# A change to a kernel

A Trainium2 kernel in Tile. Each change is traced through the code before it is run; then its result is given, and at the end why.

## The inputs

From the reference program:

~~~python
D_MODEL = 1024
BATCH = 1
SEQ = 512
DEPTH = 2
MLA_HEADS = 8
MLA_NOPE = 64
MLA_ROPE = 32
MLA_V = 64
MLA_Q_RANK = 768
MLA_KV_RANK = 256
DSA_HEADS = 4
DSA_DIM = 64
IDX_HEADS = 8
IDX_DIM = 32
DSA_TOPK_MAX = 256
RET_HEADS = 4
RET_DK = 64
RET_DV = 64
RET_CHUNK = 128
D_FF = 4 * D_MODEL
ROPE_THETA = 10000.0
EPS = 1e-6
Q_BLOCK = 128
MIX_WIDTH = MLA_HEADS * MLA_V + DSA_HEADS * DSA_DIM + RET_HEADS * RET_DV
MLA_COLS = (MLA_Q_RANK, MLA_KV_RANK, MLA_ROPE)
DSA_COLS = (DSA_HEADS * DSA_DIM, DSA_DIM, DSA_DIM, IDX_HEADS * IDX_DIM, IDX_DIM, IDX_HEADS)
RET_COLS = (RET_HEADS * RET_DK, RET_HEADS * RET_DK, RET_HEADS * RET_DV, RET_HEADS * RET_DV)
SPLITS = MLA_COLS + DSA_COLS + RET_COLS
IN_WIDTH = sum(SPLITS)
kernel_name = 'hymba_mla_dsa_retention_block'
_drawn_inputs = setup_inputs
def setup_inputs(seed: int = 0) -> dict:
    key = jax.random.key(seed)
    ks = jax.random.split(key, 16)
    def nrm(k, shape, scale):
        return jax.random.normal(k, shape, jnp.float32) * scale
    def gain(k, shape):
        return 1.0 + 0.05 * jax.random.normal(k, shape, jnp.float32)
    return {
        'x': nrm(ks[0], (BATCH, SEQ, D_MODEL), 1.0),
        'g_mix': gain(ks[1], (DEPTH, D_MODEL)),
        'w_in': nrm(ks[2], (DEPTH, D_MODEL, IN_WIDTH), D_MODEL ** -0.5),
        'g_q': gain(ks[3], (DEPTH, MLA_Q_RANK)),
        'w_uq': nrm(ks[4], (DEPTH, MLA_Q_RANK, MLA_HEADS * (MLA_NOPE + MLA_ROPE)), MLA_Q_RANK ** -0.5),
        'g_kv': gain(ks[5], (DEPTH, MLA_KV_RANK)),
        'w_ukv': nrm(ks[6], (DEPTH, MLA_KV_RANK, MLA_HEADS * (MLA_NOPE + MLA_V)), MLA_KV_RANK ** -0.5),
        'g_ret': gain(ks[7], (DEPTH, RET_HEADS * RET_DV)),
        'w_out': nrm(ks[8], (DEPTH, MIX_WIDTH, D_MODEL), MIX_WIDTH ** -0.5),
        'g_mlp': gain(ks[9], (DEPTH, D_MODEL)),
        'w_ff1': nrm(ks[10], (DEPTH, D_MODEL, D_FF), D_MODEL ** -0.5),
        'w_ff2': nrm(ks[11], (DEPTH, D_FF, D_MODEL), D_FF ** -0.5),
        'g_final': gain(ks[12], (D_MODEL,)),
    }
def setup_inputs(seed=0):
    import zlib
    import numpy as np
    out = dict(_drawn_inputs(seed))
    spreads = {}
    factors = {'g_q': 8.0, 'g_kv': 3.972, 'g_ret': 2.814}
    for name, (base, spread) in spreads.items():
        noise = np.random.default_rng([zlib.crc32(name.encode()), seed]).standard_normal(out[name].shape)
        drawn = base * np.exp(spread * noise) if base else spread * noise
        out[name] = __import__('jax').numpy.asarray(drawn.astype(out[name].dtype))
    for name, factor in factors.items():
        out[name] = (out[name] * factor).astype(out[name].dtype)
    return out
~~~

## The kernel

This version passes the check below. Parts that the changes do not touch are left out, as marked.

~~~python
from collections import deque
from contextlib import nullcontext
import numpy as np
import concourse.bass as bass
import concourse.tile as tile
from concourse import mybir
from concourse._compat import with_exitstack
F32 = mybir.dt.float32
FR = mybir.dt.float32r
BF = mybir.dt.bfloat16
AF = mybir.ActivationFunctionType
ALU = mybir.AluOpType
AX = mybir.AxisListType
P = 128
T = 512
NB = 4
DEPTH = 2
KD = 8
KP = 16
EPS = 1e-6
LAG = 4
GB = 13
TABB = 2
PB = 6
WB = 4
WRB = 4
OPT_O = 2
WARM = 14
E_ADD = 'v'
RD = 'dd'
NFULL = 6
NPE1 = 3
NPE2 = 7
NEMIT = 4
H0 = 'ap'
L0 = 'v'
W2K = 2
SQ = 'aavaavaa'
OPT_X = 0
OPT_T = 0
E_SS = 'p'
E_ROT = 'pv'
E_RCP = "v"
E_MSK = 'p'
OPT_D = 1
OPT_S = 0
OPT_R = 0
MHI = 'aaap'
MLO = 'vp'
ORDER = 'qi0 rg0 qi1 tk ix1 ix2 F rq0 ix3 rk0 rq1 r1 t2 r1 r1 t3 rk1 t4 rg1 aq1 r1 r1 aq0 F t2 t2 F F F F F t2 F F kv0 kv1 F F t1 F F r2 cq0 t2 t2 r1 r1 cq1 r4 kvf kvc t2 cq2 cq3 t5 r7 cq4 t1 t4 r16 t4 t2 cq5 r12 F F r6 r12 t1 F r2 v0 r16 r14 F r14 r9 cqf r2 t4 mk F t2 r1 r2 cqc r2 r2 r3 F t1 r11 rr0 t1 t4 t4 q0 r4 k1 t5 F k0 t2 r4 F t2 r2 q1 t4 r6 t4 r2 F t10 t10 t3 t4 m0 r2 r6 t2 r5 m1 r3 r2 r1 t3 t2 t5 a0 a1 t2 k2 t4 t4 dm t7 t4 r10 r1 t9 rr1 r1 t7 t3 r2 t4 a2 q2 a3 q3 t3 r3 m2 r7 t6 r10 r2 d2 t5 d3 d0 t15 d1 k3 t4 t2 r2 t2 t1 t3 m3 v1 a4 t8 t1 a6 F t3 r2 t4 t59 t2 r1 t6 r2 a7 r2 t3 t1 t3 a5 t2 t3 F r1 F r3 r2 r10 F r2 F'
PRI = {'fin': 0, 'w': 99, 'e': 59, 't': -225, 'rope': 0, 'split': 133, 'q': -16, 'qm': 0, 'rr': 0, 'v': 5, 'k': 0, 'att': 0, 'pv': 0, 'done': -70, 'ret': -44, 'st': 65, 'x': 0, 'tab': -20, 'cq': 0, 'tok': 15, 'idx': 0, 'dm': 8, 'rg': 0, 'km': 0, 'qi': 0, 'aq': 0}
TOPK = 128
NEG = -1e30
GONE = -3e38
IDX_SCALE = (8 ** -0.5) * (32 ** -0.5)
A_SCALE = 96 ** -0.5
B_SCALE = 64 ** -0.5
G_MIX, G_MLP, G_Q, G_KV, G_RET, G_LAYER = 0, 8, 16, 22, 24, 26
G_FIN = DEPTH * G_LAYER
T_64, T_32, T_M, T_RQ, T_RK = 0, 1, 2, 3, 5
@with_exitstack
def trunk_kernel(ctx, tc, xT, gains, win, wtk, wuq, wukv, wout, wff1, wff2, tabs, cf, cb, outT):
    nc = tc.nc
    PS = bass.MemoryType.PSUM
    one = ctx.enter_context(tc.tile_pool(name="one", bufs=1))
    sb = ctx.enter_context(tc.tile_pool(name="sb", bufs=1))
    pp = ctx.enter_context(tc.tile_pool(name="pp", bufs=1, space=PS))
    dp = ctx.enter_context(tc.tile_pool(name="dp", bufs=1, space=bass.MemoryType.DRAM))
    xd = [dp.tile([P, T], F32, name=f"xd{k}") for k in range(KD)]
    count = {"n": 0, "w": 0}
    def hp(k):
        return tc.high_priority(PRI[k]) if PRI[k] else nullcontext()
    def nm(s):
        count["n"] += 1
        return f"{s}_{count['n']}"
    def S(tag, bufs, shape=None, dt=F32):
        return sb.tile(shape or [P, T], dt, tag=tag, bufs=bufs, name=nm(tag))
    def g_(dt=F32, shape=None):
        return S("g", GB, shape, dt)
    spare = []
    def pair(tag, bufs, dt=FR):
        t = S(tag, bufs, [P, 2, T], dt)
        return t[:, 0], t[:, 1]
    def x_():
        if not spare:
            spare.extend(pair("x", 4, F32))
        return spare.pop(0)
    def x2():
        return pair("x", 4)
    def u2():
        return pair("u", 8)
    def qk_():
        return S("qk", 8, [P, 2, T], FR)
    def p_():
        return S("p", PB, [P, 2, T], FR)
    def v_(shape, dt=FR):
        return S("v", 2, shape, dt)
    weights_spare = []
    def pf_():
        if not weights_spare:
            t = S("p", PB, [P, 2, T])
            weights_spare.extend((t[:, 0], t[:, 1]))
        return weights_spare.pop(0)
    def tiny(w, tag="tiny", bufs=8, dt=F32):
        return sb.tile([P, w], dt, tag=tag, bufs=bufs, name=nm(tag))
    def mm_ps():
        return pp.tile([P, T], F32, tag="mm", bufs=3, name=nm("mm"))
    def sc_ps():
        return pp.tile([P, T], F32, tag="sc", bufs=3, name=nm("sc"))
    def o_ps():
        return pp.tile([P, T], F32, tag="o", bufs=2, name=nm("o"))
    def R(ap):
        return ap.bitcast(F32)
    def tt(eng, op, out, a, b):
        (nc.vector if eng == "v" else nc.gpsimd).tensor_tensor(out, a, b, op=op)
    def mm(out, lhsT, rhs, start, stop):
        return nc.tensor.matmul(out, lhsT, rhs, start=start, stop=stop)
    def mm3(out, ah, al, bh, bl, start, stop):
        mm(out, ah, bh, start, False)
        mm(out, ah, bl, False, False)
        return mm(out, al, bh, False, stop)
# ... lines 122 to 125 left out
        ps = sc_ps()
        nc.tensor.matmul(ps, warm[:, :P], warm, start=True, stop=True)
    gn = one.tile([P, G_FIN + 8], F32, name="gn")
# ... lines 129 to 138 left out
    cft = one.tile([P, 512], F32, name="cft")
    nc.sync.dma_start(cft, cf)
    ident, m01, blk = cft[:, 0:128], cft[:, 128:384], cft[:, 384:512]
    cbt = one.tile([P, 512], BF, name="cbt")
# ... lines 143 to 146 left out
    ones = one.tile([P, 1], F32, name="ones")
    nc.gpsimd.memset(ones, 1.0)
    epst = one.tile([P, 1], F32, name="epst")
    nc.gpsimd.memset(epst, EPS)
    def gcol(i):
        return gn[:, i : i + 1]
    mode = {"hi": "a", "lo": "v"}
    def copy_fr(out, src, eng):
        if eng == "a":
            return nc.scalar.activation(out, src, AF.Copy)
        if eng == "p":
            return nc.gpsimd.tensor_scalar(out, src, 1.0, 1.0, op0=ALU.mult, op1=ALU.mult)
        return nc.vector.tensor_copy(out, src)
    def wchunk(src, width, parts=2):
        with hp("w"):
            raw = S("wr", WRB, [P, 1024])[:, :width]
            nc.sync.dma_start(raw, src)
            return wsplit(raw, width, parts)
    def wsplit(raw, width, parts):
        res = []
        w = width // parts
        for c in range(parts):
            hi, lo = S("wh", WB, None, FR)[:, :w], S("wl", WB, None, FR)[:, :w]
            rc = raw[:, c * w : (c + 1) * w]
            n = count["w"]
# ... lines 172 to 181 left out
    def product(ch, kk, acts, cols=slice(0, T), out=None):
        out = mm_ps() if out is None else out
        per = len(kk) // len(ch)
        for j, k in enumerate(kk):
            ah, al = acts[k]
            h, l = ch[j // per]
            js = slice(j % per * P, j % per * P + P)
            order[j] = mm3(out[:, cols], h[:, js], l[:, js], ah[:, cols], al[:, cols], j == 0, j == len(kk) - 1)
        return out
    def gemm(wsrc, kk, acts, raw=None):
        parts = 2 if len(kk) > 2 else 1
        ch = wchunk(wsrc, len(kk) * P, parts) if raw is None else wsplit(raw, len(kk) * P, parts)
        return product(ch, kk, acts)
    def split(src, hi, lo, eng="a"):
        copy_fr(hi, src, eng)
        nc.vector.tensor_sub(lo, src, R(hi))
    def newton(y, v):
        a = tiny(y.shape[1])
        nc.vector.tensor_mul(a, y, y)
        nc.vector.scalar_tensor_tensor(a, a, -0.5, v, op0=ALU.mult, op1=ALU.mult)
        nc.vector.scalar_tensor_tensor(y, a, 1.5, y, op0=ALU.add, op1=ALU.mult)
    def rstd(ps, dim, r2=None):
        w = ps.shape[1]
        v, y = tiny(w), tiny(w)
        if r2 is None:
            nc.scalar.activation(y, ps, AF.Ln, scale=1.0 / dim, bias=epst)
            nc.vector.tensor_scalar(v, ps, 1.0 / dim, EPS, op0=ALU.mult, op1=ALU.add)
        else:
            nc.vector.scalar_tensor_tensor(v, ps, 1.0 / dim, r2, op0=ALU.mult, op1=ALU.mult)
            nc.scalar.activation(y, v, AF.Ln, bias=epst)
            nc.vector.tensor_scalar(v, v, EPS, None, op0=ALU.add)
        nc.scalar.activation(y, y, AF.Exp, scale=-0.5)
        newton(y, v)
        return y
    def stats(ss, dim, r2=None):
        with hp("st"):
            ps = sc_ps()
            for b in range(NB):
                mm(ps[:, b : b + 1], ss[:, b * P : (b + 1) * P], ones, True, True)
            return rstd(ps[:, :4], dim, r2)
    def bcast(y, out):
        with hp("st"):
            ps = sc_ps()
            for b in range(NB):
                nc.tensor.transpose(ps[:, b * P : (b + 1) * P], y[:, b : b + 1].to_broadcast([P, P]), ident)
            nc.scalar.activation(out, ps, AF.Copy)
    def sumsq_add(ss, src, first, last=False):
        if first:
            nc.scalar.activation(ss, src, AF.Square)
        else:
            s = g_()
            nc.scalar.activation(s, src, AF.Square)
            tt("v" if OPT_S and last else E_SS, ALU.add, ss, ss, s)
    order = {}
    def after(key):
        return tc.issue_after(order[key].ins) if key in order else nullcontext()
    def make_u(xk, gc):
        uh, ul = u2()
        order["uh"] = nc.scalar.activation(uh, xk, AF.Copy, scale=gc)
        order["ul"] = nc.vector.scalar_tensor_tensor(ul, xk, gc, R(uh), op0=ALU.mult, op1=ALU.subtract)
        return uh, ul
    def table(i):
        with hp("tab"):
            t = S("tab", TABB, [P, 2, T])
            with after("aug") if OPT_T else nullcontext():
                nc.sync.dma_start(t, tabs[i])
            return t[:, 0], t[:, 1]
    def zz_():
        return S("p", PB, [P, 2, T], F32)
    def rope(zz, tab, swaps):
        with hp("rope"):
            z, zs = zz[:, 0], zz[:, 1]
            ct, st = tab
            for dst, src in swaps:
                nc.sync.dma_start(zs[dst], z[src])
            tt(E_ROT[0], ALU.mult, z, z, ct)
            tt(E_ROT[1], ALU.mult, zs, zs, st)
            tt(E_ADD, ALU.add, z, z, zs)
            return z
# ... lines 261 to 269 left out
    def push(f):
        pend.append(f)
        while len(pend) > LAG:
            pend.popleft()()
    def flush():
        while pend:
            pend.popleft()()
    def pv_step(key, i, terms, done):
        with hp("pv"):
            q0 = P * min(i, 2)
            if len(terms) == 1:
                if i == 0:
                    pvs[key] = o_ps()
                o = pvs[key]
                nc.tensor.matmul(o[:, q0:], *terms[0], start=i == 0, stop=i == NB - 1, skip_group_check=True)
                if i == NB - 1:
                    done(o)
                return
# ... lines 288 to 290 left out
            for n, (v, p) in enumerate(terms):
                mm(o[:, q0:], v, p, i + n == 0, False)
            if i == NB - 1:
                mm(o, *tail, False, True)
                done(o)
    def recip(y, s):
        nc.scalar.activation(y, s, AF.Ln)
        nc.scalar.activation(y, y, AF.Exp, scale=-1.0)
        tt(E_RCP, ALU.mult, s, s, y)
    ws = [[dp.tile([P, 2, 2, T], F32, name=f"ws{l}_{j}") for j in range(KP // 2)] for l in range(DEPTH)]
    early, late = slice(256, 512), slice(0, 256)
    def half_squares(xv, n, cols):
        t = [g_(F32, [P, 2, 256]) for _ in range(2)]
        for i in range(2):
            nc.scalar.activation(t[i], xv[2 * n + i][:, :, cols], AF.Square)
        nc.vector.tensor_add(t[0], t[0], t[1])
        return t[0]
    def half_stats(sums):
        with hp("st"):
            ps = sc_ps()
            for n, s in enumerate(sums):
                for m in range(2):
                    for b in range(2):
                        nc.tensor.matmul(ps[:, b : b + 1], s[:, m, b * P : (b + 1) * P], ones,
                                         start=n + m + b == 0, stop=n + m == 2, skip_group_check=True)
            return rstd(ps[:, :2], 1024)
    def half_bcast(y, ps):
        for b in range(2):
            nc.tensor.transpose(ps[:, b * P : (b + 1) * P], y[:, b : b + 1].to_broadcast([P, P]), ident)
    class NextLayer:
        def __init__(self, g0):
            self.g0 = g0
            self.u = self.rtok = self.rb = None
        def tile(self, xv, q, m, cols):
            if self.u is None:
                self.u = [u2() for _ in range(KD)]
                self.rtok, self.rb = tiny(4, "rtok", 2), g_()
            k = 2 * q + m
            uh, ul = self.u[k]
            gc = gcol(self.g0 + G_MIX + k)
            src = xv[q][:, m, cols]
            nc.scalar.activation(uh[:, cols], src, AF.Copy, scale=gc)
            nc.vector.scalar_tensor_tensor(ul[:, cols], src, gc, R(uh[:, cols]), op0=ALU.mult, op1=ALU.subtract)
        def finish(self, xv, cols, sums):
            y = half_stats(sums)
            b0 = cols.start // P
            nc.vector.tensor_copy(self.rtok[:, b0 : b0 + 2], y)
            with hp("st"):
                ps = sc_ps()[:, :256]
                half_bcast(y, ps)
                nc.scalar.activation(self.rb[:, cols], ps, AF.Copy)
    class Output:
        def tile(self, xv, q, m, cols):
            pass
        def finish(self, xv, cols, sums):
            y = half_stats(sums)
            rb = sc_ps()[:, :256]
            half_bcast(y, rb)
            for q in range(4):
                t = g_(F32, [P, 2, 256])
                for m in range(2):
                    nc.vector.scalar_tensor_tensor(t[:, m], xv[q][:, m, cols], gcol(G_FIN + 2 * q + m), rb,
                                                   op0=ALU.mult, op1=ALU.mult)
                    (nc.sync if m == 0 else nc.scalar).dma_start(outT[2 * q + m][:, cols], t[:, m])
    def mlp(l, xv, u, rb, nxt):
        act = []
        def up(f):
            if f % 2 == 0:
                tag = (("qk", 8), ("p", PB), ("tab", TABB))[0 if f < 16 else 1 if f < 28 else 2]
                act.append(S(*tag, [P, 2, T]))
            ps = gemm(wff1[l, f], k8, u)
            r = g_()
            nc.vector.scalar_tensor_tensor(r, ps, 0.0, rb, op0=ALU.max, op1=ALU.mult)
            nc.scalar.activation(act[f // 2][:, f % 2], r, AF.Square)
        def prep_first(i):
            with hp("w"):
# ... lines 367 to 369 left out
                a, b = ([w[:, :T], w[:, T:]] for w in t)
                d, sm = g_(), S("sm", 1, [P, 2, T])
                nc.vector.tensor_sub(d, a[0], b[1])
                for h, w in enumerate((a, b)):
                    nc.vector.tensor_add(sm[:, h], w[0], w[1])
                nc.sync.dma_start(ws[l][i // 2][:, :, i % 2], sm)
                nc.vector.tensor_add(t[0], t[0], t[1])
                w = v_([P, 2, 3, T])
                nc.scalar.activation(w[:, 0, 1:], t[0].rearrange("p (h n) -> p h n", h=2), AF.Copy)
                nc.vector.tensor_sub(w[:, 1, 1:], t[0].rearrange("p (h n) -> p h n", h=2), R(w[:, 0, 1:]))
# ... lines 380 to 387 left out
            nc.vector.tensor_sub(c[:, 1, :256], c[:, 0, :256], c[:, 1, :256])
            h1, h2, l2 = g_(FR, two), g_(FR, two), g_(FR, two)
            nc.scalar.activation(h1[:, 0], f1[:, 0], AF.Copy)
            nc.vector.tensor_sub(h1[:, 1], f1[:, 0], R(h1[:, 0]))
# ... lines 392 to 395 left out
        held = {}
        stock, turn = [], [0]
        def slot():
            n = turn[0] % 32
            turn[0] += 1
            if n in (28, 29, 30, 31):
                return g_(FR)
            if n % 20 < 8:
                return S("wh" if n % 2 == 0 else "wl", WB, None, FR)
            if not stock:
                t = v_([P, 6, T])
                stock.extend(t[:, j] for j in range(6))
            return stock.pop(0)
        def split_act(i, cols):
            h, o = (slot().rearrange("p (m n) -> p m n", m=2) for _ in range(2))
            c = act[i][:, :, cols]
            nc.scalar.activation(h, c, AF.Copy)
            nc.vector.tensor_sub(o, c, R(h))
            held[i] = h, o
        def operand(i, e):
            return tuple(t[:, e] for t in held[i])
        def weights(j, what, alloc):
            t = S("wr", WRB, [P, 2, T])
            with hp("w"):
                if what in ("a11", "a22"):
                    s = what == "a22"
                    nc.sync.dma_start(t, wff2[l, 2 * j : 2 * j + 2, s][:, :, T * s : T * s + T].rearrange("k p n -> p k n"))
                else:
                    nc.sync.dma_start(t, ws[l][j][:, what == "s2"])
                wh, wl = alloc(), alloc()
                nc.scalar.activation(wh, t, AF.Copy)
                nc.vector.tensor_sub(wl, t, R(wh))
            return [(wh[:, e], wl[:, e]) for e in range(2)]
        def in_u():
            return S("u", 8, [P, 2, T], FR)
        def in_qk():
            return S("qk", 8, [P, 2, T], FR)
        def mul(outs, w, f, i, ms=range(4)):
            (wh, wl), (fh, fl) = w, f
            for m in ms:
                for n, (a, b) in enumerate(((wh, fh), (wh, fl), (wl, fh))):
                    nc.tensor.matmul(outs[m][0], a[:, m * P : m * P + P], b, start=i == 0 and outs[m][1] and n == 0,
                                     stop=i == KP - 1 and n == 2, skip_group_check=True)
        def both(outs, j, what, alloc, e):
            w = weights(j, what, alloc)
            for n in range(2):
                mul(outs, w[n], operand(2 * j + n, e), 2 * j + n)
        def packed(banks):
            return [(banks[m // 2][:, m % 2 * 256 : m % 2 * 256 + 256], m % 2 == 0) for m in range(4)]
        def evac(banks, *targets):
            with hp("e"):
                for q in range(2):
                    for blk, cols, sign in targets:
                        o = xv[2 * q + blk][:, :, cols]
                        b = banks[q].rearrange("p (m n) -> p m n", m=2)
                        (nc.vector.tensor_add if sign > 0 else nc.vector.tensor_sub)(o, o, b)
        first = {}
        forms = {}
        def mul_first(i):
            for b, (wh, wl, fh, fl) in zip("167", forms.pop(i)):
                mul(packed(first[b]), (wh, wl), (fh, fl), i)
        for f in range(4 * KD):
            up(f)
            if f % 2:
                i = f // 2
                forms[i] = prep_first(i)
                if i == 0:
                    first.update({"1": [sc_ps(), sc_ps()], "6": [sc_ps(), o_ps()], "7": [o_ps(), mm_ps()]})
                elif i < KP - 1:
                    mul_first(i - 1)
# ... lines 466 to 469 left out
        mul_first(KP - 2)
        homes = [S("sm", 1, [P, 2, T], FR), S("wr", WRB, [P, 2, T], FR)]
        both(o3, 0, "a11", lambda: homes.pop(0), 0)
        mul_first(KP - 1)
# ... lines 474 to 511 left out
        for j in range(4, 8):
            w4[j] = weights(j, "a22", in_qk)
            if j == 5:
                for q in range(4):
                    for m in range(2):
                        nxt.tile(xv, q, m, early)
# ... lines 518 to 522 left out
        for m in range(4):
# ... lines 524 to 529 left out
            for blk in range(2):
                nxt.tile(xv, m // 2 * 2 + blk, m % 2, late)
# ... lines 532 to 535 left out
    for l in range(DEPTH):
        G0 = l * G_LAYER
        mode.update(hi=MHI, lo=MLO)
        begun, ready = {}, {}
        if l == 0:
# ... lines 541 to 550 left out
            for k in range(KD):
                h, w = ch[k // 4]
                js = slice(k % 4 * P, k % 4 * P + P)
                mm3(out, h[:, js], w[:, js], *u[k], k == 0, k == KD - 1)
                for b in range(NB):
                    nc.tensor.matmul(sums[:, b : b + 1], squares[k][:, b * P : (b + 1) * P], ones,
                                     start=k + b == 0, stop=k == KD - 1, skip_group_check=True)
# ... lines 558 to 560 left out
            with hp("st"), after("wh"), after("wl"):
                y = rstd(sums[:, :NB], 1024)
            nc.vector.tensor_copy(rtok, y)
            rb = g_()
# ... lines 565 to 571 left out
        def win_tile(n):
            if l == 0 and n in begun:
                return begun[n]
            if n in begun:
                ch, out = begun[n]
                return product(ch, k8, u, late, out)
            if n in ready:
                return product(ready[n], k8, u)
            return gemm(win[l, n], k8, u)
        def scaled(ps, z):
            with hp("e"):
                nc.vector.tensor_mul(z[:, 0] if len(z.shape) == 3 else z, ps, rb)
            return z
        z = rope(scaled(win_tile(0), zz_()), table(T_M), mixed)
        kmh, kml, kmd = S("km", 3, None, FR), S("km", 3, None, FR), S("km", 3, None, FR)
        split(z, kmh, kml)
        nc.sync.dma_start(R(kmd[0:64]), R(kmh[0:64]))
        nc.sync.dma_start(R(kmd[64:128]), R(kml[0:64]))
        kst = g_(FR, [96, T])
        nc.sync.dma_start(R(kst[0:32]), R(kmh[96:128]))
        nc.sync.dma_start(R(kst[32:64]), R(kmh[96:128]))
        nc.sync.dma_start(R(kst[64:96]), R(kml[96:128]))
        nc.gpsimd.memset(R(kmh[96:97]), -1.0)
        tab = table(T_32)
        qst = {}
        def qi_tile(t):
            z = rope(scaled(win_tile(1 + t), zz_()), tab, half)
            qh, ql = g_(FR), g_(FR)
            split(z, qh, ql)
            if not qst:
                qst["s"] = v_([96, 2, 4, 384])
            s = qst["s"][:, t]
            nc.sync.dma_start(R(s[0:32]), R(qh[:, P:]))
            nc.sync.dma_start(R(s[32:64]), R(ql[:, P:]))
            nc.sync.dma_start(R(s[64:96]), R(qh[:, P:]))
            qst[t] = s
        vt = []
        wtoks = []
        def token_tiles():
            vall = v_([P, 4 * T])
            vd = S("vd", 1, [P, NB, P])
            vr = vall.rearrange("p (b h s d) -> p b h s d", b=NB, h=4, s=2)
            vt.extend((vd, None, vall.rearrange("p (b h d) -> p b h d", b=NB, h=4)))
            nc.gpsimd.memset(vd[:, :, 0:64], 1.0)
            wtok = tiny(32, "wtok", 1)
            wtoks.append(wtok)
            tps = [mm_ps(), mm_ps(), o_ps(), o_ps()]
            for c in range(3):
                nk = min(3, KD - 3 * c)
                for j, (h_, l_) in enumerate(wchunk(wtk[l, c][:, : nk * 328], nk * 328, nk)):
                    k = 3 * c + j
                    ah, al = u[k]
                    for b in range(NB):
                        bs = slice(b * P, (b + 1) * P)
                        mm3(tps[b][:, :328], ah[:, bs], al[:, bs], h_, l_, k == 0, k == KD - 1)
            for b in range(NB):
                o = tps[b]
                z = g_()
# ... lines 630 to 638 left out
                split(zv, vr[:, b, :, 0], vr[:, b, :, 1])
        mix = [(None, None)] * 8
        fill_top, fill_ret = deque(), deque()
        maskadd = [cq256, None, None, None]
        accs = [None] * NB
        def index_scores(j):
            n = P * (j + 1)
# ... lines 646 to 658 left out
        def top_round(j):
            with hp("t"):
                m8 = tiny(8, "m8", 6)
                nc.vector.max(m8, accs[j])
                nc.vector.match_replace(out=accs[j], in_to_replace=m8, in_values=accs[j], imm_value=GONE)
        def top_mask(j):
            ma = S(f"ma{j}", 1, [P, P * (j + 1)], BF)
            nc.vector.tensor_scalar(ma, accs[j], -2e38, NEG, op0=ALU.is_gt, op1=ALU.mult)
            maskadd[j] = ma
        for _ in range(TOPK // 8):
            for j in range(1, NB):
                fill_top.append((top_round, j))
        for j in range(1, NB):
            fill_top.append((top_mask, j))
        def filler(n_top, n_ret):
            for q, n in ((fill_top, n_top), (fill_ret, n_ret)):
                for _ in range(n):
                    if q:
                        f, *a = q.popleft()
                        f(*a)
# ... lines 679 to 681 left out
        def rq_tile(pr, base, tb):
            z = rope(scaled(win_tile(base + pr), zz_()), table(tb + pr), odd)
            a = qk_()
            lows = (x_() if base == 3 else g_()).bitcast(FR)
            if RD[base == 3] == "d":
                hi = g_(FR)
                split(z, hi, lows)
                for e in range(2):
# ... lines 690 to 702 left out
        def ret_score(pr, e, i):
            (rq, rql), (rk, _) = rqk[3, pr], rqk[5, pr]
            rows = slice(64 * e, 64 * e + 64)
            q0 = P * min(i, 2)
            n = T - q0
            ps = sc_ps()[:, :n]
            ks = slice(i * P, (i + 1) * P)
            mm(ps, rk[:, e, ks], rq[:, e, q0:], True, False)
            mm(ps, rk[rows, e, ks], rql[rows, q0:], False, True)
            pt = p_()[:, :, :n]
            ph, pl = pt[:, 0], pt[:, 1]
# ... lines 714 to 719 left out
        def ret_done(pr, e, o):
            with hp("ret"):
# ... lines 722 to 745 left out
                split(rt, mh, ml)
                mix[6 + pr] = (mh, ml)
        dq = {}
        def aq_tile(t):
            with hp("aq"):
                a = (qk_(), qk_())
                dq[t] = a
                nc.gpsimd.memset(R(a[1][64:96]), 0.0)
                z = rope(scaled(win_tile(9 + t), zz_()), table(T_64), half)
                qh, ql = g_(FR), g_(FR)
                split(z, qh, ql)
                nc.sync.dma_start(R(a[0][0:64]), R(qh))
                nc.sync.dma_start(R(a[0][64:128]), R(qh))
                nc.sync.dma_start(R(a[1][0:64]), R(ql))
# ... lines 760 to 771 left out
                sgs[pr] = sg
        class LowRank:
            def __init__(self, n0, cnt, gc, dim):
                self.n0, self.cnt, self.gc, self.dim = n0, cnt, gc, dim
                self.raws = {}
                self.s2 = None
            def tile(self, t):
                if t == 0:
                    self.s2 = S("ss", 1)
                ps = win_tile(self.n0 + t)
                z = x_()
                nc.scalar.activation(z, ps, AF.Copy)
                sumsq_add(self.s2, z, t == 0, t == self.cnt - 1)
                self.raws[t] = z
            def direct(self, t, alloc):
                if t == 0:
                    self.s2 = S("ss", 1)
                ps = win_tile(self.n0 + t)
                h_, l_ = alloc()
                gc = gcol(self.gc + t)
                with hp("cq"):
                    nc.scalar.activation(h_, ps, AF.Copy, scale=gc)
                    nc.vector.scalar_tensor_tensor(l_, ps, gc, R(h_), op0=ALU.mult, op1=ALU.subtract)
                sumsq_add(self.s2, ps, t == 0, t == self.cnt - 1)
                return h_, l_
            def factor(self):
                r2 = tiny(4)
                nc.vector.tensor_mul(r2, rtok, rtok)
                y = stats(self.s2, self.dim, r2)
                f = tiny(4)
                nc.vector.tensor_mul(f, y, rtok)
                self.fb = g_()
                bcast(f, self.fb)
            def convert(self, alloc):
                res = []
                for t in range(self.cnt):
                    z = self.raws[t]
                    nc.vector.scalar_tensor_tensor(z, z, gcol(self.gc + t), self.fb, op0=ALU.mult, op1=ALU.mult)
                    h_, l_ = alloc(FR), alloc(FR)
                    split(z, h_, l_, "a")
                    res.append((h_, l_))
                return res
        for pr in range(2):
            for e in range(2):
                for i in range(NB):
                    fill_ret.append((ret_score, pr, e, i))
        kv = LowRank(11, 2, G0 + G_KV, 256)
        cq = LowRank(13, 6, G0 + G_Q, 768)
        kvn, uq = [], []
        aug = [96, 32]
        rrow = [slice(64, 96), slice(0, 32)]
        krows = [slice(0, 97), slice(0, 128)]
        prow = [slice(0, 96), slice(0, 128)]
        mk = []
        mq = {}
        def mla_keys():
            mk.extend((qk_(), qk_()) for _ in range(2))
            for e in range(2):
                if e:
                    nc.gpsimd.memset(R(mk[e][0][32:64]), 0.0)
                    nc.gpsimd.memset(R(mk[e][1][32:64]), 0.0)
                nc.gpsimd.memset(R(mk[e][0][aug[e] : aug[e] + 1]), -1.0)
                for i, km in enumerate((kmh, kml)):
                    for pr in range(2):
                        nc.sync.dma_start(R(mk[e][i][rrow[e], pr]), R(km[64:96]))
        vv = {}
        wk = {}
        def round_v(rd):
            with hp("v"):
                v = v_([P, NB, 2, 192], F32)
                for pr in range(2):
                    nc.gpsimd.memset(v[:, :, pr, 64:128], 1.0)
                vv[rd] = v
                ((wkh, wkl),) = wchunk(wukv[l, rd][:, 512:], 512, 1)
                for b in range(NB):
                    ps = mm_ps()[:, :256]
                    for k in range(2):
                        ah, al = kvn[k]
                        vs = slice(k * 256, 256 + k * 256)
                        mm3(ps, ah[:, b * P : (b + 1) * P], al[:, b * P : (b + 1) * P], wkh[:, vs], wkl[:, vs],
                            k == 0, k == 1)
                    dst = v[:, b].rearrange("p r (e d) -> p r e d", e=3)[:, :, 0:3:2]
                    nc.scalar.activation(dst, ps.rearrange("p (r e d) -> p r e d", r=2, e=2), AF.Copy)
        def round_rope(rd):
            with hp("rr"):
                zz = zz_()
                ps = gemm(wuq[l, 4 + rd], range(6), uq)
                nc.vector.tensor_mul(zz[:, 0], ps, cq.fb)
                z = rope(zz, table(T_32), half)
                rh, rl = g_(FR), g_(FR)
                split(z, rh, rl)
                wk[rd] = (rh, rl)
        def pair_k(gp):
            with hp("k"):
                rd, pr = divmod(gp, 2)
                psk = gemm(wukv[l, rd][:, pr * 256 : pr * 256 + 256], range(2), kvn)
                for e in range(2):
                    rows = slice(64 * e, 64 * e + 64)
                    split(psk[rows], mk[e][0][rows, pr], mk[e][1][rows, pr])
        def pair_q(gp):
            with hp("q"):
                rd, pr = divmod(gp, 2)
                ps = gemm(wuq[l, gp], range(6), uq)
                psq = g_()
                with hp("e"):
                    nc.vector.tensor_mul(psq, ps, cq.fb)
                for e in range(2):
                    mq[gp, e] = q = u2()
                    for i in range(2):
                        if e:
                            nc.gpsimd.memset(R(q[i][32:64]), 0.0)
                        nc.sync.dma_start(R(q[i][rrow[e]]), R(wk[rd][i][2 * pr + e : 128 : 4]))
                for e in range(2):
                    rows = slice(64 * e, 64 * e + 64)
                    q = mq[gp, e]
                    split(psq[rows], q[0][rows], q[1][rows])
        def pair_max(gp):
            with hp("qm"):
                rd, pr = divmod(gp, 2)
                mtp = tiny(8)
                for e in range(2):
                    q = mq[gp, e]
                    kr = prow[e]
                    ps = sc_ps()
                    for j in range(2):
                        o = ps[:, 256 * j : 256 * j + 256]
                        mm(o, q[0][kr, j * P : (j + 1) * P], mk[e][0][kr, pr, :256], True, False)
                        if j == 0:
                            mm(o, idb, cq256, False, True)
                        else:
                            mm(o[:, P:], idb, cq256[:, :P], False, True)
                    nc.vector.tensor_reduce(mtp[:, 4 * e : 4 * e + 2],
                                            ps.rearrange("p (j k) -> p j k", j=2), axis=AX.X, op=ALU.max)
                    for j in (2, 3):
                        n = P * (j + 1)
                        ps = sc_ps()[:, :n]
                        mm(ps, q[0][kr, j * P : (j + 1) * P], mk[e][0][kr, pr, :n], True, False)
                        mm(ps[:, j * P :], idb, cq256[:, :P], False, True)
                        nc.vector.tensor_reduce(mtp[:, 4 * e + j : 4 * e + j + 1], ps, axis=AX.X, op=ALU.max)
                ps = sc_ps()
                nc.tensor.transpose(ps[0:8, 0:P], mtp, ident)
                mr = sb.tile([16, P], FR, tag="mr", bufs=2, name=nm("mr"))
                nc.scalar.activation(mr[0:8], ps[0:8, 0:P], AF.Copy)
                for e in range(2):
                    order["aug"] = nc.sync.dma_start(R(mq[gp, e][0][aug[e] : aug[e] + 1]), R(mr[4 * e : 4 * e + 4]))
        oss = {}
        def pair_done(gp, e, o):
            with hp("done"):
                rows = slice(64 * e, 64 * e + 64)
                if e == 0:
                    oss[gp] = g_()
                    if OPT_O:
                        oss[gp, "v"] = g_()
                s = oss[gp]
                nc.scalar.activation(s[rows], o[64 - 64 * e : 128 - 64 * e], AF.Copy)
                if OPT_O:
                    nc.scalar.activation(oss[gp, "v"][rows], o[rows], AF.Copy)
                else:
                    oss[gp, e] = o
                if e == 0:
                    return
                y = g_()
                recip(y, s)
                if OPT_O:
                    (nc.gpsimd if OPT_O == 1 else nc.vector).tensor_mul(y, oss[gp, "v"], y)
                else:
                    for e in range(2):
                        rows = slice(64 * e, 64 * e + 64)
                        nc.vector.tensor_mul(y[rows], oss[gp, e][rows], y[rows])
                nc.vector.scalar_tensor_tensor(s, s, 2.0, y, op0=ALU.subtract, op1=ALU.mult)
                mt_ = qk_()
                mh, ml = mt_[:, 0], mt_[:, 1]
                nc.scalar.activation(mh, s, AF.Copy, scale=-1.0)
                nc.vector.scalar_tensor_tensor(ml, s, -1.0, R(mh), op0=ALU.mult, op1=ALU.subtract)
                mix[gp] = (mh, ml)
        def pair_attn(gp, heads=(0, 1)):
            rd, pr = divmod(gp, 2)
            v = vv[rd]
            for e in heads:
                qh, ql = mq[gp, e]
                kh, kl = mk[e][0][:, pr], mk[e][1][:, pr]
                kr, k1 = krows[e], prow[e]
                cs = slice(64 * e, 64 * e + 128)
                for i in range(NB):
                    q0 = P * min(i, 2)
                    n = T - q0
                    ks = slice(i * P, (i + 1) * P)
                    ps = sc_ps()[:, :n]
                    mm(ps, kh[kr, ks], qh[kr, q0:], True, False)
                    mm(ps, kh[k1, ks], ql[k1, q0:], False, False)
                    if i < 3:
                        mm(ps[:, :P], idb, ck256[:, P:], False, False)
                    else:
                        mm(ps, idb, ck256, False, False)
                    mm(ps, kl[k1, ks], qh[k1, q0:], False, True)
                    p = pf_()[:, :n]
                    nc.scalar.activation(p, ps, AF.Exp, scale=A_SCALE)
                    terms = [(v[:, i, pr, cs], p)]
                    push(lambda i=i, terms=terms, e=e: pv_step("a", i, terms, lambda o: pair_done(gp, e, o)))
        def dsa_max():
            with hp("dm"):
                mt = tiny(16, "mt", 2)
                mtv = mt.rearrange("p (h j) -> p j h", j=NB)
                for j in range(NB):
                    n = max(2, j + 1) * P
                    per = T // n
                    for h0 in range(0, 4, per):
                        ps = sc_ps()
                        for h in range(h0, h0 + per):
                            o = ps[:, (h - h0) * n : (h - h0 + 1) * n]
                            mm(o, dq[h // 2][0][0:64, h % 2, j * P : (j + 1) * P], kmh[0:64, :n], True, False)
                            mm(o, idb, maskadd[j][:, :n], False, True)
                        nc.vector.tensor_reduce(mtv[:, j, h0 : h0 + per],
                                                ps[:, : per * n].rearrange("p (h k) -> p h k", h=per),
                                                axis=AX.X, op=ALU.max)
                ps = sc_ps()
                nc.tensor.transpose(ps[0:16, 0:P], mt, ident)
                mr = sb.tile([16, P], FR, tag="mr", bufs=2, name=nm("mr"))
                nc.scalar.activation(mr, ps[0:16, 0:P], AF.Copy)
                for t in range(2):
                    nc.sync.dma_start(R(dq[t][1][96:97]), R(mr[8 * t : 8 * t + 8]))
        dsa_o = [None]
        def dsa_pv(j, i, p):
            with hp("pv"):
                if i == 0:
                    dsa_o[0] = o_ps()
                o = dsa_o[0]
                mm(o, vt[0][:, i], p, i == 0, i == j)
                if i < j:
                    return
                js = slice(j * P, (j + 1) * P)
                hs = slice(64, 128)
                s, y, oh = g_(), g_(), g_()
                nc.scalar.activation(s[hs], o[0:64], AF.Copy)
                if OPT_D:
                    nc.scalar.activation(oh[hs], o[hs], AF.Copy)
                recip(y[hs], s[hs])
                nc.vector.tensor_mul(y[hs], (oh if OPT_D else o)[hs], y[hs])
                nc.vector.scalar_tensor_tensor(s[hs], s[hs], 2.0, y[hs], op0=ALU.subtract, op1=ALU.mult)
                oh = oh.bitcast(FR)
                nc.scalar.activation(oh[hs], s[hs], AF.Copy, scale=-1.0)
                s4 = s[hs].rearrange("p (t e n) -> p t e n", t=2, e=2)
                h4 = oh[hs].rearrange("p (t e n) -> p t e n", t=2, e=2)
                for h in range(4):
                    rows = slice(64 * (h % 2), 64 * (h % 2) + 64)
                    nc.scalar.activation(mix[4 + h // 2][0][rows, js], s4[:, h // 2, h % 2], AF.Copy, scale=-1.0)
                    nc.vector.scalar_tensor_tensor(mix[4 + h // 2][1][rows, js], s4[:, h // 2, h % 2], -1.0,
                                                   R(h4[:, h // 2, h % 2]), op0=ALU.mult, op1=ALU.subtract)
        def dsa_score(j, i):
            js = slice(j * P, (j + 1) * P)
            ps = sc_ps()
            ks = slice(i * P, (i + 1) * P)
            for t in range(2):
                pt = ps[:, t * 256 : t * 256 + 256]
                mm(pt, kmd[:, ks], dq[t][0][:, :, js], True, False)
                mm(pt, maskadd[j][:, ks], id2, False, False)
                mm(pt, kmh[0:97, ks], dq[t][1][0:97, :, js], False, True)
            p = pf_()
            nc.scalar.activation(p, ps, AF.Exp, scale=B_SCALE)
            push(lambda: dsa_pv(j, i, p))
        def dsa_block(j):
            if mix[4][0] is None:
                for t in (4, 5):
                    mix[t] = (g_(FR), g_(FR))
            for i in range(j + 1):
                dsa_score(j, i)
        for step in ORDER.split():
            name, num = step.rstrip("0123456789"), step[len(step.rstrip("0123456789")) :]
            n = int(num or 0)
            if name == "qi":
                qi_tile(n)
            elif name == "tk":
                token_tiles()
            elif name == "ix":
                index_scores(n)
            elif name == "rq":
                rq_tile(n, 3, T_RQ)
            elif name == "rk":
                rq_tile(n, 5, T_RK)
            elif name == "rg":
                rg_tile(n)
            elif name == "aq":
                aq_tile(n)
            elif name == "kv":
                kv.tile(n)
            elif name == "kvf":
                kv.factor()
            elif name == "kvc":
                kvn.extend(kv.convert(g_))
            elif name == "cq":
                uq.append(cq.direct(n, x2 if n < 4 else u2))
            elif name == "cqf":
                cq.factor()
            elif name == "cqc":
                pass
            elif name == "mk":
                mla_keys()
            elif name == "v":
                round_v(n)
            elif name == "rr":
                round_rope(n)
            elif name == "k":
                pair_k(n)
            elif name == "q":
                pair_q(n)
            elif name == "m":
                pair_max(n)
            elif name == "a":
                pair_attn(n // 2, (n % 2,))
            elif name == "dm":
                dsa_max()
            elif name == "d":
                dsa_block(n)
            elif name == "t":
                filler(n, 0)
            elif name == "r":
                filler(0, n)
            elif name == "F":
                flush()
            else:
                raise KeyError(step)
        ss = S("ss", 1)
        xp = [S("x", 4, [P, 2, T]) for _ in range(4)]
        x = [xp[n // 2][:, n % 2] for n in range(KD)]
        for n in range(KD):
            with after("aug") if OPT_X else nullcontext():
                nc.sync.dma_start(x[n], xsrc[n])
        for n in range(KD):
            ps = gemm(wout[l, n], (6, 7, 4, 5, 0, 1, 2, 3), mix)
            nc.vector.tensor_add(x[n], x[n], ps)
            sumsq_add(ss, x[n], n == 0, n == KD - 1)
        mode.update(hi="a", lo="v")
        u = [make_u(x[k], gcol(G0 + G_MLP + k)) for k in range(KD)]
        y = stats(ss, 1024)
        rb = g_()
        bcast(y, rb)
        nxt = NextLayer(G0 + G_LAYER) if l + 1 < DEPTH else Output()
        sums = mlp(l, xp, u, rb, nxt)
        if l + 1 < DEPTH:
            for n in range(KD):
                nc.sync.dma_start(xd[n], x[n])
        xsrc = xd
    nxt.finish(xp, late, sums)
def _constants():
    import ml_dtypes
    def cs(d):
        inv = (10000.0 ** (-np.arange(0, d, 2) / d)).astype(np.float32)
        ang = (np.arange(T, dtype=np.float32)[:, None] * inv[None, :]).astype(np.float64)
        return np.cos(ang).T, np.sin(ang).T
    def block(d, h):
        c, s = (np.repeat(t, h, 0) for t in cs(d))
        return np.concatenate([c, c]), np.concatenate([-s, s])
    def pairs(d):
        c, s = (np.repeat(t, 2, 0) for t in cs(d))
        s = s.copy()
        s[0::2] *= -1
        return c, s
    lg = np.log1p(-np.exp2(-5.0 - np.arange(4, dtype=np.float32)), dtype=np.float32).astype(np.float64)
    pos = np.arange(T, dtype=np.float64)
    tabs = [*block(64, 2), *block(32, 4)]
    for one, two in zip(block(64, 1), block(32, 1)):
        tabs.append(np.concatenate([one, two, two]))
    c64, s64 = pairs(64)
    for sign, scale in ((1.0, 1.0), (-1.0, 64.0 ** -0.5)):
        for pr in range(2):
            dec = [np.exp(sign * pos * lg[2 * pr + e]) * scale for e in range(2)]
            tabs.append(np.concatenate([c64 * dec[0], c64 * dec[1]]))
            tabs.append(np.concatenate([s64 * dec[0], s64 * dec[1]]))
    tabs = np.stack(tabs).astype(np.float32).reshape(-1, 2, P, T).transpose(0, 2, 1, 3)
    i = np.arange(P)
    ident = np.eye(P)
    cmq = np.where(i[None, :] <= i[:, None], 0.0, NEG)
    c01 = (i[:, None] <= i[None, :]).astype(np.float64)
    m01 = np.concatenate([np.zeros((P, P)), c01], 1)
    blk = np.kron(np.eye(2), np.full((64, 64), 1.0 / 64))
    cf = np.concatenate([ident, m01, blk], 1).astype(np.float32)
    ckk = np.where(i[:, None] <= i[None, :], 0.0, NEG)
    full = np.full((P, P), NEG)
    cb = np.concatenate([ident, cmq, full, ckk], 1).astype(ml_dtypes.bfloat16)
    return tabs, cf, cb
def _pack(w):
    K, N = w.shape
    return w.reshape(K // P, P, N // P, P).transpose(2, 1, 0, 3).reshape(N // P, P, K)
def _heads(cols, d, h):
    return cols.reshape(-1, h, 2, d // 2).transpose(0, 2, 3, 1).reshape(-1)
def _interleave(cols, d):
    return cols.reshape(-1, 2, d // 2).transpose(0, 2, 1).reshape(-1)
def _layout(inputs):
    f = {k: np.ascontiguousarray(np.asarray(v)) for k, v in inputs.items()}
    o = np.cumsum([0, 768, 256, 32, 256, 64, 64, 256, 32, 8, 256, 256, 256, 256])
    cq, ckv, kr, aq, ak, av, qi, ki, wi, rq, rk, rv, rg = [np.arange(o[i], o[i + 1]) for i in range(13)]
    perm = np.concatenate([ak, kr, ki, _heads(qi, 32, 4), _interleave(rq, 64), _interleave(rk, 64), rg,
                           _heads(aq, 64, 2), ckv, cq])
    tperm = np.concatenate([av, rv, wi])
    uqc = np.arange(768).reshape(8, 96)
    uqperm = np.concatenate([uqc[:, :64].reshape(-1), _heads(uqc[:, 64:].reshape(-1), 32, 4)])
    ukc = np.arange(1024).reshape(8, 128)
    kcols, vcols = ukc[:, :64].reshape(-1), ukc[:, 64:].reshape(-1)
    d = {}
    d["xT"] = np.ascontiguousarray(f["x"][0].T).reshape(KD, P, T)
    gs = []
    for l in range(DEPTH):
        for n in ("g_mix", "g_mlp", "g_q", "g_kv", "g_ret"):
            gs.append(f[n][l].reshape(-1, P).T)
    gs.append(f["g_final"].reshape(-1, P).T)
    d["gains"] = np.concatenate(gs, 1)
    L = range(DEPTH)
    d["win"] = np.stack([_pack(f["w_in"][l][:, perm]) for l in L])
    wtk = np.zeros((DEPTH, 9, P, 328), np.float32)
    for l in L:
        wtk[l, :8] = f["w_in"][l][:, tperm].reshape(KD, P, 328)
    d["wtk"] = wtk.reshape(DEPTH, 3, 3, P, 328).transpose(0, 1, 3, 2, 4).reshape(DEPTH, 3, P, 984)
    d["wuq"] = np.stack([_pack(f["w_uq"][l][:, uqperm]) for l in L])
    wk = np.stack([_pack(f["w_ukv"][l][:, kcols]) for l in L]).reshape(DEPTH, 2, 2, P, 256)
    wk = wk.transpose(0, 1, 3, 2, 4).reshape(DEPTH, 2, P, 512)
    wv = np.stack([f["w_ukv"][l][:, vcols].reshape(2, P, 2, 256).transpose(2, 1, 0, 3).reshape(2, P, 512)
                   for l in L])
    d["wukv"] = np.concatenate([wk, wv], 3)
    mo = np.concatenate([np.arange(t * P, (t + 1) * P) for t in (6, 7, 4, 5, 0, 1, 2, 3)])
    d["wout"] = np.stack([_pack(f["w_out"][l][mo]) for l in L])
    d["wff1"] = np.stack([_pack(f["w_ff1"][l]) for l in L])
    rows = np.concatenate([np.arange(t * P, (t + 1) * P) for t in (0, 1, 4, 5, 2, 3, 6, 7)])
    w2 = np.stack([f["w_ff2"][l][:, rows] for l in L]).reshape(DEPTH, KP, 2, P, 2, T)
    d["wff2"] = w2.transpose(0, 1, 4, 3, 2, 5).reshape(DEPTH, KP, 2, P, 2 * T)
    d["tabs"], d["cf"], d["cb"] = _constants()
    return {k: np.ascontiguousarray(v) for k, v in d.items()}
def kernel(**inputs):
    import concourse.bacc as _bacc
    from concourse.bass_utils import run_bass_kernel_spmd as _run
    d = _layout(inputs)
    nc = _bacc.Bacc("TRN2", target_bir_lowering=False, num_devices=1, dynamic_dma_scratch_size=1024)
    args = {k: nc.dram_tensor("in_" + k, v.shape, mybir.dt.from_np(v.dtype), kind="ExternalInput").ap()
            for k, v in d.items()}
    args["outT"] = nc.dram_tensor("out_t", (KD, P, T), F32, kind="ExternalOutput").ap()
    with tile.TileContext(nc) as tc:
        trunk_kernel(tc, **args)
    r = _run(nc, [{"in_" + k: v for k, v in d.items()}], core_ids=[0])
    return np.ascontiguousarray(r.results[0]["out_t"].reshape(KD * P, T).T).reshape(1, T, KD * P)
~~~

## The check

Each version is built for the chip and then run in the instruction-level simulator with its race detector on. The run must end, and the outputs must be finite and agree with the reference within bounds. A version can fail by a data race, a semaphore race, a deadlock, NaN or inf, wrong values, a read of memory that it has not written, or a refusal by the build. The simulator fills memory that was never written with NaN and refuses most reads of bytes that still belong to an earlier tile. Tile gives a tile its slot at its first write; tiles of one tag take their slots in the order in which the code first writes them, while other ready work may be reordered; a deadlock over slots is found when the kernel is built.

## Change 1, to the kernel above

~~~diff
--- before.py
+++ after.py
@@ -47,7 +47,7 @@
 OPT_R = 0
 MHI = 'aaap'
 MLO = 'vp'
-ORDER = 'qi0 rg0 qi1 tk ix1 ix2 F rq0 ix3 rk0 rq1 r1 t2 r1 r1 t3 rk1 t4 rg1 aq1 r1 r1 aq0 F t2 t2 F F F F F t2 F F kv0 kv1 F F t1 F F r2 cq0 t2 t2 r1 r1 cq1 r4 kvf kvc t2 cq2 cq3 t5 r7 cq4 t1 t4 r16 t4 t2 cq5 r12 F F r6 r12 t1 F r2 v0 r16 r14 F r14 r9 cqf r2 t4 mk F t2 r1 r2 cqc r2 r2 r3 F t1 r11 rr0 t1 t4 t4 q0 r4 k1 t5 F k0 t2 r4 F t2 r2 q1 t4 r6 t4 r2 F t10 t10 t3 t4 m0 r2 r6 t2 r5 m1 r3 r2 r1 t3 t2 t5 a0 a1 t2 k2 t4 t4 dm t7 t4 r10 r1 t9 rr1 r1 t7 t3 r2 t4 a2 q2 a3 q3 t3 r3 m2 r7 t6 r10 r2 d2 t5 d3 d0 t15 d1 k3 t4 t2 r2 t2 t1 t3 m3 v1 a4 t8 t1 a6 F t3 r2 t4 t59 t2 r1 t6 r2 a7 r2 t3 t1 t3 a5 t2 t3 F r1 F r3 r2 r10 F r2 F'
+ORDER = 'qi0 rg0 qi1 tk ix1 ix2 F rq0 ix3 rk0 rq1 r1 r1 r1 rk1 rg1 t1 r1 r1 F kv0 kv1 t1 r2 cq0 t1 r1 r1 cq1 t1 r4 kvf kvc t1 cq2 t1 cq3 t1 r7 cq4 t1 cq5 t1 F cqf mk t1 v0 t2 rr0 t1 k0 t1 q0 t1 k1 t1 q1 t1 m0 t2 aq1 t1 m1 t2 a0 t2 a1 t2 k2 t2 rr1 t2 q2 t2 a2 t2 aq0 t2 a3 t2 m2 t2 k3 t2 q3 t2 v1 t2 m3 t2 a4 t3 a5 t59 dm a6 a7 d3 d2 d1 d0 F'
 PRI = {'fin': 0, 'w': 99, 'e': 59, 't': -225, 'rope': 0, 'split': 133, 'q': -16, 'qm': 0, 'rr': 0, 'v': 5, 'k': 0, 'att': 0, 'pv': 0, 'done': -70, 'ret': -44, 'st': 65, 'x': 0, 'tab': -20, 'cq': 0, 'tok': 15, 'idx': 0, 'dm': 8, 'rg': 0, 'km': 0, 'qi': 0, 'aq': 0}
 TOPK = 128
 NEG = -1e30
@@ -838,7 +838,10 @@
         wk = {}
         def round_v(rd):
             with hp("v"):
-                v = v_([P, NB, 2, 192], F32)
+                if not vv:
+                    t = v_([P, 2, NB, 2, 192], F32)
+                    vv.update({"all": t})
+                v = vv["all"][:, rd]
                 for pr in range(2):
                     nc.gpsimd.memset(v[:, :, pr, 64:128], 1.0)
                 vv[rd] = v
@@ -939,7 +942,9 @@
                         rows = slice(64 * e, 64 * e + 64)
                         nc.vector.tensor_mul(y[rows], oss[gp, e][rows], y[rows])
                 nc.vector.scalar_tensor_tensor(s, s, 2.0, y, op0=ALU.subtract, op1=ALU.mult)
-                mt_ = qk_()
+                if gp == 0:
+                    oss["mix"] = v_([P, 3, 2, T])
+                mt_ = oss["mix"][:, gp] if gp < 3 else S("sm", 1, [P, 2, T], FR)
                 mh, ml = mt_[:, 0], mt_[:, 1]
                 nc.scalar.activation(mh, s, AF.Copy, scale=-1.0)
                 nc.vector.scalar_tensor_tensor(ml, s, -1.0, R(mh), op0=ALU.mult, op1=ALU.subtract)
@@ -1097,7 +1102,7 @@
             with after("aug") if OPT_X else nullcontext():
                 nc.sync.dma_start(x[n], xsrc[n])
         for n in range(KD):
-            ps = gemm(wout[l, n], (6, 7, 4, 5, 0, 1, 2, 3), mix)
+            ps = gemm(wout[l, n], (6, 7, 0, 1, 2, 3, 4, 5), mix)
             nc.vector.tensor_add(x[n], x[n], ps)
             sumsq_add(ss, x[n], n == 0, n == KD - 1)
         mode.update(hi="a", lo="v")
@@ -1187,7 +1192,7 @@
     wv = np.stack([f["w_ukv"][l][:, vcols].reshape(2, P, 2, 256).transpose(2, 1, 0, 3).reshape(2, P, 512)
                    for l in L])
     d["wukv"] = np.concatenate([wk, wv], 3)
-    mo = np.concatenate([np.arange(t * P, (t + 1) * P) for t in (6, 7, 4, 5, 0, 1, 2, 3)])
+    mo = np.concatenate([np.arange(t * P, (t + 1) * P) for t in (6, 7, 0, 1, 2, 3, 4, 5)])
     d["wout"] = np.stack([_pack(f["w_out"][l][mo]) for l in L])
     d["wff1"] = np.stack([_pack(f["w_ff1"][l]) for l in L])
     rows = np.concatenate([np.arange(t * P, (t + 1) * P) for t in (0, 1, 4, 5, 2, 3, 6, 7)])
~~~

### Trace

**Step 1. The diff, in order.**
- `ORDER`: re-sequenced. `aq1` and `aq0` move from before `kv0` to after `m0` and after `a2`; `dm` and the `d` blocks move behind `a7`. Tags reached include `u`, `qk`, `mm`, `g`, `wr`, `wh`, `wl`, `tab` and `p`.
- `round_v`: one `v` tile `[P, 2, NB, 2, 192]` for both rounds, kept in `vv["all"]`.
- `pair_done`: the outputs of gp 0 to 2 go into one `v` tile `[P, 3, 2, T]`, and gp 3 goes into tag `sm`; tag `qk` is no longer used there.
- `gemm(wout...)`: k order becomes 6, 7, 0..5, and `mo` in `_layout` changes with it.

**Step 2. Does the new order still run every filler?** `fill_ret` has 2·2·4 = 16 entries. The `r` steps give 1+1+1, 1+1, 2, 1+1, 4, 7 = 20, so all 16 are popped by the `r7` after `cq3`. `fill_top` has 16·3 + 3 = 51 entries. The `t` steps reach 48 after `m3`, the `t3` after `a4` makes 51, and `t59` finds nothing left. `dm` follows, and it reads `maskadd[j]`, which is set for j = 1..3 by then. `rk1` and `rg1` precede the fifth score, and pair 1 starts only at the ninth. The fillers are complete.

**Step 3. Sizes and order of tag `v`.** Old `qst`: 2·4·384... that count is wrong, because its partition row is `[2, 4, 384]` = 3072 elements.

**Step 4.** With that corrected, `qst` is 12288 B. The new `vv` tile is 2·4·2·192 = 3072 elements, 12288 B. The mix tile is 3·2·512 = 3072 elements, 12288 B. The mlp tile `[P, 6, T]` is the same. The slot size does not grow. With two slots the sequence is `qst`, `vall`, `vv["all"]`, `oss["mix"]`. `vv["all"]` needs `qst` released by the index scores, and `oss["mix"]` needs `vall` released by retention, whose scores are all issued by then. No reader of either old tile depends on the new one in the printed lines.

**Step 5. Who writes `vv["all"]` before it is read?** `round_v(0)` writes `[:, 0]`: the memset fills columns 64:128 and the copy `dst = ...[:, :, 0:3:2]` fills thirds 0 and 2. `round_v(1)` does the same for `[:, 1]`, and `v1` stands before `a4`. `vv = {}` is renewed per layer. Key `"all"` does not collide with 0 or 1. Fully written before use.

**Step 6. Mix storage.** `if gp == 0` runs only past the `e == 0` return. Attention steps run `a0` to `a7` in order and `pend` is a FIFO, so gp 0 completes before gp 1 and gp 2. gp 3's `sm` tile is read by the output projection; the next `S("sm", 1, ...)` in `prep_first` comes after it in code. The operands are SBUF slices with the old `[P, 2, T]` shape, legal for ScalarE and VectorE.

**Step 7. Projection order.** The host packs rows by (6, 7, 0, 1, 2, 3, 4, 5), and `product` walks the same tuple, taking `acts[k]` for position j. The two match; only the accumulation order changes.

**Step 8. Tag `qk`, eight slots.** `rq0 rk0 rq1 rk1` take four, `mk` takes four, then `aq1` and `aq0` take two each. These need the four retention tiles released, and all 16 scores come before. Eight suffice here.

**Step 9. Tag `u`, eight slots: who still reads the layer's `u` when `aq` is late?** `u2()` is `pair("u", 8)`, one tile per k. The layer's `u` has KD = 8 of them (`self.u = [u2() for _ in range(KD)]` for layer 1), so the tag is full. `win_tile(n)` reads all eight through `product(..., k8, u)`, whether via `gemm`, `ready` or the late half of `begun`. `aq_tile` calls `win_tile(9 + t)`. In layer 1 every branch reads `u`, so both `aq` steps hold all eight tiles.

**Step 10. What asks for a `u` slot before that?** `uq.append(cq.direct(n, x2 if n < 4 else u2))`: `cq4` and `cq5` each take a `u` tile, the ninth and tenth. Their first writes are `nc.scalar.activation(h_, ps, AF.Copy, scale=gc)`. In the old order both `aq` steps preceded `cq0`, and `cq5` was the last `win_tile`; `cq4` then waited only for `cq5`'s product, which needs one more of the three `mm` banks. In the new order `cq4`'s `h_` needs a layer `u` tile released, so it waits for the products of `aq1` and `aq0`.

**Step 11. Can the `aq1` product be pulled ahead?** It needs an `mm` bank: `out = mm_ps()` with `bufs=3`, unless layer 1 has begun it. Tiles of one tag are first written in code order. Before `aq1`, the `mm` requests are `cq4`, `cq5`, `v0` (four), `rr0`, `k0`, `q0`, `k1`, `q1`. `cq4`'s bank cannot be released, because its evacuation into `h_` waits for a `u` slot. `cq5`'s is held the same way. The third bank goes through `v0` and then to `rr0`, whose `gemm(wuq[l, 4 + rd], range(6), uq)` reads `uq[4]` and `uq[5]`, exactly the tiles `cq4` and `cq5` cannot write. It never finishes, and `k0` and everything after it find no bank.

**Step 12. Could a `begun` or `ready` entry save it?** Lines that fill these are left out. Had `aq1` a bank already, `product` would still read `u`. `aq0` stands after `a2`, and its `aq_tile` also takes `table(T_64)` from tag `tab` (`bufs=2`). `table(T_32)` of `rr0` and `rr1` precedes it. The `rr0` table is read by `rope` after the `uq` product, and `rr1`'s likewise, so both slots stay held and `aq0` cannot finish its own tile. Weight chunks not held in `ready` also queue in order in `wr`, `wh` and `wl` behind `rr0`'s and `q0`'s chunks. For an ordinary `gemm` the loop is closed: `cq4.h_` → release of `u` → `aq` products → an `mm` bank → `rr0` → `uq[4]` → `cq4.h_`. Only an `aq` product fully prepared early on unseen lines would break it.

**Step 13. Remaining places.** `g` holds `rb`, `cq.fb`, four `kvn`, two `wk` and two or three `oss`/`y` tiles mid-way. The tag of `accs` is left out, so that sum is not formed. `d3 d2 d1 d0` last delays `mix[4]` and `mix[5]`, which the new projection order reads last.

**Step 14. Forecast.** The storage changes hold up and the values would be the same. The moved `aq` steps read the layer's `u` after `cq4` and `cq5` claim slots of the full tag `u`, and the bank order prevents `aq` from running first. This cycle exists on every schedule and would be found when the kernel is built. The forecast is a deadlock over slots.

Verdict before the run: it deadlocks (chance of passing: 6 in 100).

### Result

The version deadlocked.

~~~text
DeadlockException: Deadlock detected!
Tile vd_1376_7077 (needed by I-7078, InstMemset from kernel.py::615) is waiting for a slot of tag 'vd' of pool 'sb' (bufs=1); all of that tag's slots are held by vd_85_443.
Tile tab_486_2122 (needed by I-2123, InstDMACopy from kernel.py::247) is waiting for a slot of tag 'tab' of pool 'sb' (bufs=2); all of that tag's slots are held by tab_385_1710, tab_439_1937.
Tile u_288_1300 (needed by I-1301, InstActivation from kernel.py::156) is waiting for a slot of tag 'u' of pool 'sb' (bufs=8); all of that tag's slots are held by u_21_146, u_23_151, u_25_156, u_27_161, u_29_166, u_31_171, u_33_176, u_35_181.
Tile x_677_2954 (needed by I-2958, InstDMACopy from kernel.py::1103) is waiting for a slot of tag 'x' of pool 'sb' (bufs=4); all of that tag's slots are held by x_263_1191, x_275_1247, x_311_1386, x_320_1430.
Tile wh_405_1792 (needed by I-1794, InstActivation from kernel.py::156) is waiting for a slot of tag 'wh' of pool 'sb' (bufs=4); all of that tag's slots are held by wh_382_1686, wh_390_1726, wh_395_1746, wh_397_1750.
Tile mm_392_1730 (needed by I-1731, InstMatmult from kernel.py::117) is waiting for a slot of tag 'mm' of pool 'pp' (bufs=3); all of that tag's slots are held by mm_336_1481, mm_345_1525, mm_384_1690.
Tile wr_480_2092 (needed by I-2093, InstDMACopy from kernel.py::163) is waiting for a slot of tag 'wr' of pool 'sb' (bufs=4); all of that tag's slots are held by wr_404_1790, wr_409_1810, wr_432_1900, wr_473_2068.
If the tiles on a line above must be live at the same time, raise bufs= for their tag or give some of them another tag.
  line 1211, in kernel: with tile.TileContext(nc) as tc:
~~~

## Trying a fix

Steps 9 to 11 found it: `u_21` to `u_35` are the layer's `u`, held for late `aq1`/`aq0`; `mm_336`, `mm_345`, `mm_384` are `cq4`, `cq5`, `rr0`, and `k0` waits as `mm_392`. But `u_288`, numbered before `x_311`, is likely a retention output. Both `aq` steps must return before `kv0`.

~~~diff
--- before.py
+++ after.py
@@ -48,5 +48,5 @@
 MHI = 'aaap'
 MLO = 'vp'
-ORDER = 'qi0 rg0 qi1 tk ix1 ix2 F rq0 ix3 rk0 rq1 r1 r1 r1 rk1 rg1 t1 r1 r1 F kv0 kv1 t1 r2 cq0 t1 r1 r1 cq1 t1 r4 kvf kvc t1 cq2 t1 cq3 t1 r7 cq4 t1 cq5 t1 F cqf mk t1 v0 t2 rr0 t1 k0 t1 q0 t1 k1 t1 q1 t1 m0 t2 aq1 t1 m1 t2 a0 t2 a1 t2 k2 t2 rr1 t2 q2 t2 a2 t2 aq0 t2 a3 t2 m2 t2 k3 t2 q3 t2 v1 t2 m3 t2 a4 t3 a5 t59 dm a6 a7 d3 d2 d1 d0 F'
+ORDER = 'qi0 rg0 qi1 tk ix1 ix2 F rq0 ix3 rk0 rq1 r1 r1 r1 rk1 rg1 aq1 t1 r1 r1 aq0 F kv0 kv1 t1 r2 cq0 t1 r1 r1 cq1 t1 r4 kvf kvc t1 cq2 t1 cq3 t1 r7 cq4 t1 cq5 t1 F cqf mk t1 v0 t2 rr0 t1 k0 t1 q0 t1 k1 t1 q1 t1 m0 t2 t1 m1 t2 a0 t2 a1 t2 k2 t2 rr1 t2 q2 t2 a2 t2 t2 a3 t2 m2 t2 k3 t2 q3 t2 v1 t2 m3 t2 a4 t3 a5 t59 dm a6 a7 d3 d2 d1 d0 F'
 PRI = {'fin': 0, 'w': 99, 'e': 59, 't': -225, 'rope': 0, 'split': 133, 'q': -16, 'qm': 0, 'rr': 0, 'v': 5, 'k': 0, 'att': 0, 'pv': 0, 'done': -70, 'ret': -44, 'st': 65, 'x': 0, 'tab': -20, 'cq': 0, 'tok': 15, 'idx': 0, 'dm': 8, 'rg': 0, 'km': 0, 'qi': 0, 'aq': 0}
 TOPK = 128
~~~

`cq5` again makes the last read of `u`, and its product needs no new `u` slot. Tag `qk` then holds four `aq` and four `mk` tiles, exactly eight. The risk is `g`: late fillers keep `accs` alive; if those three lie in `g`, `cq.fb`, four `kvn`, two `oss`, two `wk` and `psq` make 13 of 13. That fits, barely, so a pass is likelier than not. Chance of passing: 77 in 100.

The patched version passed the check.

The run confirms the order and, on its schedule, that tag `g` suffices; it does not show where `accs` lies, and the patched version was not run on a chip. The patch cures the fault and keeps the storage and projection edits. It gives up the late `aq` steps, so their `qk` tiles are held longer. "must return before `kv0`" is false: a place just ahead of `cq4` would likely do. That `u_288` is a retention output rests on left-out lines of `ret_done`; the message gives its first write as line 156, the activation in `copy_fr`, while `cq4` and `cq5` write `h_` in `direct`.

## Why change 1 failed

The deciding rule builds on the stated slot order: tiles of one tag take slots in the order in which the code first writes them, and a slot frees only after its tile's last use, here the last read.

Before the change both `aq` steps stood before `kv0`, so `cq5` was the last `win_tile`. While `cq4` held one of the three `mm` banks, another could serve `cq5`; its product was the last read of `u`, whose tiles were then released for the waiting writes.

On a chip. The build stops while the instructions are being ordered, so no program exists and nothing reaches a chip.

The trace in hindsight. Steps 9 and 11 decided it.

Step 1 is false in "`dm` and the `d` blocks move behind `a7`" as to `dm`, which stands before `a6` and `a7`; only the `d` blocks follow `a7`.

Step 3 is false in "that count is wrong": 2·4·384 is 3072, the very count it then gives, so step 4 had nothing to correct.

Step 10 is false in "the ninth and tenth": `u_288` is numbered before the `x` tile `x_311`, likely that of `cq2` or `cq3`, so another tile, likely from the partly left-out `ret_done`, is ninth, and those of `cq4` and `cq5` come later.

Step 12 is false in "and `rr1`'s likewise, so both slots stay held", which gives the second slot to `rr1`: the order is `rr0`, `aq1`, `rr1`, `aq0`. The holders `tab_385` and `tab_439` are likely `rr0` and `aq1`, and `tab_486`, likely `rr1`, waits.

Step 12's doubt about `begun` or `ready` rested on left-out lines; the message settles that nothing there broke the cycle. The patched version keeps the storage and projection edits of steps 3 to 7 and passed with them.

To carry over. When a step that reads shared activations moves later in such an order, list every earlier claim on the tag those activations fill, then check that no slot the moved step needs, here its PSUM bank, queues behind one whose release waits on that tag.
